# A change to a kernel

A Trainium2 kernel in raw Bass. Each change is traced through the code before it is run; then its result is given, and at the end why.

## The inputs

From the reference program:

~~~python
D_MODEL = 1024
BATCH = 1
SEQ = 256
DEPTH = 1
CHUNK = 64
Q_BLOCK = 128
A_HEADS = 8
A_HEAD_DIM = D_MODEL // 16
A_WIDTH = A_HEADS * A_HEAD_DIM
POOL_WINDOWS = (2, 4, 8, 16)
POOL_GROUPS = len(POOL_WINDOWS)
POOL_WIDTH = D_MODEL // 4
POOL_GROUP_DIM = POOL_WIDTH // POOL_GROUPS
CONV_WIDTH = D_MODEL // 4
CONV_K = 3
N_BRANCH = 3
MIX_WIDTH = A_WIDTH + POOL_WIDTH + CONV_WIDTH
D_FF = 4 * D_MODEL
RMS_EPS = 1e-6
NEG_INF = -1e30
IN_COLS = 3 * A_WIDTH + A_HEADS + POOL_WIDTH + 3 * CONV_WIDTH + N_BRANCH * D_MODEL
MIX_WIDTH_2 = D_MODEL
HEAD_DIM = 64
A_WIDTH_2 = D_MODEL // 4
B_WIDTH = D_MODEL // 2
C_WIDTH = D_MODEL // 4
A_HEADS_2 = A_WIDTH_2 // HEAD_DIM
B_HEADS = B_WIDTH // HEAD_DIM
C_GROUPS = C_WIDTH // HEAD_DIM
IN_COLS_2 = 2 * A_WIDTH_2 + 3 * B_WIDTH + 2 * C_WIDTH
CHUNK_2 = 128
MOBA_BLOCK = 256
MOBA_TOPK = 3
Q_BLK = 64
CONV_WIDTH_2 = 31
MEM_LEN = 256
X_HEADS = 4
X_HEAD_DIM = D_MODEL // X_HEADS
D_FF_2 = 4 * D_MODEL
EPS = 1e-6
def setup_inputs(seed=0):
    out = dict(first_inputs(seed))
    for name, value in second_inputs(seed + 1).items():
        if name != "x":
            out[name + "_2"] = value
    return out
def setup_inputs(seed=0):
    import zlib
    import numpy as np
    out = dict(_drawn_inputs(seed))
    spreads = {}
    factors = {'g_mix_post': 2.904,
     'g_ff_pre': 2.889,
     'g_ff_post': 3.222,
     'b_f': 64.0,
     'pool_scale': 2.904,
     'gate_ln_g_2': 14.076,
     'gate_ln_b_2': 35.165,
     'b_s_2': 25.903,
     'b_dw_2': 3.026,
     'conv_gn_b_2': 20.365,
     'conv_gn_g_2': 4.137,
     'post_ffn_g_2': 2.732}
    for name, (base, spread) in spreads.items():
        noise = np.random.default_rng([zlib.crc32(name.encode()), seed]).standard_normal(out[name].shape)
        drawn = base * np.exp(spread * noise) if base else spread * noise
        out[name] = __import__('jax').numpy.asarray(drawn.astype(out[name].dtype))
    for name, factor in factors.items():
        out[name] = (out[name] * factor).astype(out[name].dtype)
    return out
~~~

## The kernel

This version passes the check below. Parts that the changes do not touch are left out, as marked.

~~~python
from contextlib import ExitStack, contextmanager
import numpy as np
import concourse.bass as bass
import concourse.mybir as mybir
from concourse.alu_op_type import AluOpType as ALU
F32 = mybir.dt.float32
F32R = mybir.dt.float32r
ACT = mybir.ActivationFunctionType
AX = mybir.AxisListType
P = 128
D = 1024
S = 256
NT = S // P
KD = D // P
UK = 2
UN = 512
RING = 4
NEG = -1e30
EPS = 1e-6
NH, DH = 8, 64
XH, XD = 4, 256
# ... lines 22 to 27 stand in the diff
    def value(self):
        return self.n if self.turn is None else self.turn * self.per + self.n
def done(instruction, counter):
    instruction.then_inc(counter.sem, 1)
    counter.n += 1
    return (counter, counter.value())
def wait(engine, *marks):
    for counter, value in marks:
        engine.wait_ge(counter.sem, value)
# ... lines 37 to 46 left out
        c.turn, c.n = None, starts[c] + per * turns
def as_f32(ap):
    return ap.bitcast(F32)
# ... lines 50 to 52 left out
def emit(nc, t, out, ctx):
    pe, act, dve, pool, sp = nc.tensor, nc.scalar, nc.vector, nc.gpsimd, nc.sync
    def sb(name, shape, dt=F32):
        return ctx.enter_context(nc.sbuf_tensor(name, [P] + shape, dt))
# ... lines 57 to 64 left out
    h_f32 = sb("h_f32", [KD, S])
    h_hi = sb("h_hi", [KD, S], F32R)
    h_lo = sb("h_lo", [KD, S], F32R)
    br_hi = sb("branch_hi", [KD, S], F32R)
    br_lo = sb("branch_lo", [KD, S], F32R)
    mem_k = sb("mem_k", [KD, S])
    mem_v = sb("mem_v", [NT, D])
    gates = sb("gates", [3 * KD, S])
# ... lines 73 to 76 left out
    soft = sb("softmax", [2, 384])
    probT = sb("prob_T", [2, 512])
    rows = sb("post_rows", [2, D])
    rowtmp = sb("row_tmp", [D])
# ... lines 81 to 96 stand in the diff
    stats6 = sb("bn_stats", [2, 6])
    w_fl = sb("w_fl", [KD, NH])
    fl = sb("forget_logits", [NT, NH])
    logf = sb("log_f", [NT, NH])
# ... lines 101 to 103 left out
    bf_row = sb("b_f_row", [NH])
# ... lines 105 to 107 left out
    ws_T = sb("w_s_T", [4, P])
    bs_row = sb("b_s_rows", [2, P])
    ln_rows = sb("gate_ln_rows", [2, 256])
    bank = [ctx.enter_context(nc.psum_tensor(f"bank{b}", [P, UN], F32)) for b in range(8)]
# ... lines 112 to 115 left out
    used = ctx.enter_context(nc.semaphore("used"))
    ada_used = ctx.enter_context(nc.semaphore("ada_used"))
    PE, AC, VE, PO = counter("pe_done"), counter("act_done"), counter("dve_done"), counter("pool_done")
    def arrivals(name):
        c = counter(name)
        def start(engine, dst, src):
            engine.dma_start(dst, src).then_inc(c.sem, 16)
            c.n += 16
            return (c, c.n)
        return start
    def AV(ins):
        return done(ins, VE)
    def AA(ins):
        return done(ins, AC)
    def then_v(ins):
        m = done(ins, VE)
        wait(dve, m)
        return m
# ... lines 134 to 139 left out
    def load(u, slot, src):
        if not (isinstance(u, int) and u < RING):
            sp.wait_ge(lo_done, u - (RING - 1))
        sp.dma_start(raw[:, slot], src).then_inc(raw_in[slot], 16)
    def load_ada(a, src):
        u, slot = a
        if not (isinstance(u, int) and u < 2):
            sp.wait_ge(ada_used, u - 1)
        sp.dma_start(ada_raw[:, slot], src).then_inc(ada_in[slot], 16)
# ... lines 149 to 159 left out
            with sp.Fori(peel, slabs) as i:
                one(i)
        return u0 + slabs * RING
    def load_list(u0, srcs):
# ... lines 164 to 197 stand in the diff
    u = load_slabs(u, 3, w_in, ada0=4)
    u = load_slabs(u, 5, w_in, c0=1544, ada0=7)
    u = load_slabs(u, 3, w_in, c0=1544 + 5 * UN)
    u = load_slabs(u, 2, w_br)
    u = load_slabs(u, 2, t["w_out"][0])
    FF_STEPS = 8
# ... lines 204 to 224 left out
    def then_p(ins):
        m = done(ins, PO)
        wait(pool, m)
        return m
    then_p(pool.memset(ident[:, :], 0.0))
    ident_ok = then_p(pool.affine_select(out=ident[:, :], in_=ident[:, :], compare_op=ALU.not_equal, fill=1.0, base=0,
                                       pattern=[[-1, P]], channel_multiplier=1))
    ones_ok = then_p(pool.memset(ones[:, :], 1.0))
    then_p(pool.memset(upper[:, :], 1.0))
    upper_ok = then_p(pool.affine_select(out=upper[:, 0:P], in_=upper[:, 0:P], compare_op=ALU.is_ge, fill=0.0, base=0,
                                       pattern=[[1, P]], channel_multiplier=-1))
    then_p(pool.memset(mask[:, :], 0.0))
    mask_ok = then_p(pool.affine_select(out=mask[:, :], in_=mask[:, :], compare_op=ALU.is_ge, fill=8 * NEG, base=P,
                                      pattern=[[-1, S]], channel_multiplier=1))
    then_p(pool.iota(dist[:, :], pattern=[[1, S]], base=-P, channel_multiplier=-1,
                     allow_small_or_imprecise_dtypes=True))
    dist_ok = then_p(pool.affine_select(out=dist[:, :], in_=dist[:, :], compare_op=ALU.is_ge, fill=NEG, base=P,
                                      pattern=[[-1, S]], channel_multiplier=1))
# ... lines 243 to 249 left out
        wpool_in = ld_wp(pool, wpool[s:s + 64, g // 2, s:s + 64], t["w_pool"][0][g])
    iota_ok = then_p(pool.iota(cnt16[:, 2, :], pattern=[[1, 16]], base=1, channel_multiplier=0,
                               allow_small_or_imprecise_dtypes=True))
    for g, w in enumerate(WINDOWS):
# ... lines 254 to 260 stand in the diff
        a, kc = ada_sum["slab"], ada_sum["kc"]
        if a >= A_SLABS:
            return
# ... lines 264 to 272 left out
        else:
            wait(dve, ada_sum["last"])
            ins = dve.scalar_tensor_tensor(out=acc, in0=w, scalar=silu_c[:, kc:kc + 1], in1=acc,
                                           op0=ALU.mult, op1=ALU.add)
        ada_sum["last"] = AV(ins)
        if k == UK - 1:
            wait(dve, ada_sum["last"])
# ... lines 280 to 284 left out
    def split(u, slot):
        first = isinstance(u, int) and u < RING
# ... lines 287 to 291 left out
        dve.tensor_tensor(lo[:, slot], raw[:, slot], as_f32(hi[:, slot]), ALU.subtract).then_inc(lo_done, 1)
# ... lines 293 to 298 left out
    bank_free = [[] for _ in range(8)]
    def claim(*banks):
        for b in banks:
            wait(pe, *bank_free[b])
            bank_free[b] = []
    def three_passes(out_ap, a_hi, a_lo, b_hi, b_lo, start, stop, skip=False):
        pe.matmul(out_ap, a_hi, b_hi, start=start, stop=False, skip_group_check=skip)
        pe.matmul(out_ap, a_hi, b_lo, start=False, stop=False, skip_group_check=skip)
        return pe.matmul(out_ap, a_lo, b_hi, start=False, stop=stop, skip_group_check=skip)
    def unit_tokens(slot, k0, in_hi, in_lo, outs, first, last, cols=slice(0, UN), start_first=True):
# ... lines 309 to 315 left out
    def unit_features(slot, k0, in_hi, in_lo, banks, first, last, tiles=4):
        for k in range(UK):
            for f in range(tiles):
                o = banks[f // 2][:, (f % 2) * S:(f % 2) * S + S]
                fc = slice(f * P, f * P + P)
                mm = three_passes(o, hi[:, slot, k, fc], lo[:, slot, k, fc], in_hi[:, k0 + k, :], in_lo[:, k0 + k, :],
                                  first and k == 0 and f % 2 == 0, last and k == UK - 1, skip=True)
        return mm
    at = [0]
    parity = [0]
    def next_unit(kind, *args, **kw):
# ... lines 327 to 329 left out
        kind(slot, *args, **kw).then_inc(used, 1)
        at[0] += 1
        split_next()
    def used_up_to(u):
        return (UsedMark, u)
    UsedMark = Counter(used)
    def slab(kind, in_hi, in_lo, between=None, before=None):
        b0 = 2 * parity[0]
        parity[0] ^= 1
        claim(b0, b0 + 1)
        for j in range(RING):
            if before:
                before(j)
            next_unit(kind, UK * j, in_hi, in_lo, [bank[b0], bank[b0 + 1]] if kind is unit_features
                      else [bank[b0][:, :], bank[b0 + 1][:, :]], first=(j == 0), last=(j == RING - 1))
# ... lines 345 to 402 stand in the diff
        dst_hi = h_hi if dst_hi is None else dst_hi
        dst_lo = h_lo if dst_lo is None else dst_lo
        wait(dve, ready)
        then_v(dve.tensor_copy(dst_hi[:, ks, :], src[:, ks, :]))
        return AV(dve.tensor_tensor(dst_lo[:, ks, :], src[:, ks, :], as_f32(dst_hi[:, ks, :]), ALU.subtract))
    def evac_copy(b0, ready, dst):
        wait(act, ready)
        m0 = AA(act.copy(dst(0), bank[b0][:, :]))
        wait(dve, ready)
        m1 = AV(dve.tensor_copy(dst(1), bank[b0 + 1][:, :]))
        bank_free[b0], bank_free[b0 + 1] = [m0], [m1]
# ... lines 414 to 439 stand in the diff
        for s in range(n_slabs):
            for j in range(4):
                mm = pe.matmul(bank[b][:, c0 + 4 * s + j:c0 + 4 * s + j + 1], ada_acc[:, slot + s, j * P:j * P + P],
                               ones[:, 0:1], start=True, stop=True, skip_group_check=True)
        return done(mm, PE)
    def load_row(dst, name, c0=0, group=None):
        return (group or arrivals(name + "_row_in"))(act, dst, t[name][0:1, c0:c0 + D].broadcast_to([P, D]))
    def ada_row(slot, dst, gain_in):
        claim(6, 7)
        for s in range(2):
            mm = pe.matmul(bank[6 + s][:, :], ones[:, :], ada_acc[:, slot + s, :], start=True, stop=True)
        ps = done(mm, PE)
        wait(dve, ps, gain_in)
        for s in range(2):
            cs = slice(s * UN, s * UN + UN)
            added = AV(dve.tensor_tensor(dst[:, cs], dst[:, cs], bank[6 + s][:, :], ALU.add))
            wait(dve, added)
# ... lines 457 to 478 stand in the diff
    k_ok = evac_copy(b0, ps, lambda i: pair(kT, 2 * i))
    claim(4)
    wait(pe, small_in)
    for tt in range(NT):
        for k in range(KD):
            mm = pe.matmul(bank[4][:, tt * NH:tt * NH + NH], h_f32[:, k, tt * P:tt * P + P], w_fl[:, k, :],
                           start=(k == 0), stop=(k == KD - 1))
    fl_ps = done(mm, PE)
    wait(dve, fl_ps, small_in)
    for tt in range(NT):
        m = AV(dve.tensor_tensor(fl[:, tt, :], bank[4][:, tt * NH:tt * NH + NH], bf_row[:, :], ALU.add))
    wait(dve, m)
    bank_free[4] = [m]
# ... lines 492 to 502 left out
    b0, ps = slab(unit_tokens, h_hi, h_lo)
# ... lines 504 to 512 left out
    bank_free[4] = [cum_ok]
# ... lines 514 to 530 left out
        ps = done(mm, PE)
# ... lines 532 to 572 left out
        ps = done(mm, PE)
# ... lines 574 to 584 left out
        ps = done(mm, PE)
        bank_free[7] = [m1]
        return to_branch(6, slice(0, S), tile, ps)
    def to_branch(b, cols, tile, ps, scale=None, n=1):
        dst_hi = br_hi[:, tile:tile + n].rearrange("p a s -> p (a s)")
        dst_lo = br_lo[:, tile:tile + n].rearrange("p a s -> p (a s)")
        wait(act, ps)
        if scale is None:
            m = AA(act.copy(dst_hi, bank[b][:, cols]))
            wait(dve, m)
            m = AV(dve.tensor_tensor(dst_lo, bank[b][:, cols], as_f32(dst_hi), ALU.subtract))
        else:
            m = AA(act.activation(dst_hi, bank[b][:, cols], ACT.Copy, scale=scale))
            wait(dve, m)
            m = AV(dve.scalar_tensor_tensor(out=dst_lo, in0=bank[b][:, cols], scalar=scale, in1=as_f32(dst_hi),
                                            op0=ALU.mult, op1=ALU.subtract))
        bank_free[b] = [m]
        return m
# ... lines 603 to 619 left out
    att1_waits = [*q_ok, *k_ok, cum_ok, upper_ok, mask_ok]
# ... lines 621 to 626 left out
    wait(pe, ada_sum["ready"][7])
    ps_row, row0_ok = ada_row(0, gate_m_row, row_in)
    claim(4)
# ... lines 630 to 636 stand in the diff
    b0, ps = slab(unit_features, h_hi, h_lo)
    mixB_ok = evac_copy(b0, ps, lambda i: pair(mix, 4 + 2 * i))
    wait(dve, *mixA_ok, rcount_ok, pool_consts)
    pooled = soft_free = gates[:, 18:20]
    PADW = 16
    for tile in range(2):
# ... lines 643 to 645 left out
        src = pad_u[:, tile, 0:PADW + S]
        bufs = (win_a, win_b)
        for step in range(2 * tile + 2):
            shift = 2 ** step
# ... lines 650 to 656 left out
            src = dst
        for rows_, buf in ((slice(0, 64), low), (slice(64, P), src)):
            then_v(dve.tensor_tensor(pooled[rows_, tile, :], buf[rows_, PADW:PADW + S], rcount[rows_, tile, :],
                                     ALU.mult))
            pool_in = then_v(dve.tensor_tensor(pooled[rows_, tile, :], pooled[rows_, tile, :], mix[rows_, tile, :],
                                               ALU.subtract))
    claim(7)
    wait(pe, pool_in, wpool_in, wp_zero)
# ... lines 665 to 673 stand in the diff
    for tile in range(2):
# ... lines 675 to 681 stand in the diff
                then_v(dve.scalar_tensor_tensor(out=conv_y[:, tile, :], in0=pad_u[:, tile, k:k + S], scalar=wcol,
                                                in1=conv_y[:, tile, :], op0=ALU.mult, op1=ALU.add))
        conv_ok = then_v(dve.tensor_tensor(conv_y[:, tile, :], conv_y[:, tile, :], mix[:, 4 + tile, :], ALU.mult))
    conv_br = split_to_branch(conv_y, 6, 2, conv_ok)
    wait(act, conv_br)
    for s in range(6):
# ... lines 688 to 691 left out
        b0, ps = slab(unit_features, h_hi, h_lo, between=between)
# ... lines 693 to 697 left out
        if s == 1:
            assert ada_sum["slab"] == A_SLABS
            claim(4)
# ... lines 701 to 710 stand in the diff
            row_in = load_row(rowtmp[:, :], "g_ff_post", 0, ff_rows)
            _, row1_ok = ada_row(2, rows[:, 1, :], row_in)
    spare = soft_tmp = gates
    merged_ok = []
    for n in range(2):
        sets = ((0, 1), (2, 3), (4, 5)) if n == 0 else ((6, 7), (0, 1), (2, 3))
        got = []
        for br, (units, banks) in enumerate(zip(((0, 1), (2,), (3,)), sets)):
            claim(*banks)
            if n == 0:
                wait(pe, *(pair_state["branch"] if br == 0 else [pool_ok] if br == 1 else [conv_br]))
            for j in units:
                next_unit(unit_features, UK * j, br_hi, br_lo, [bank[b] for b in banks], first=(j == units[0]),
                          last=(j == units[-1]))
# ... lines 725 to 734 left out
            if br:
                for i in range(2):
                    wait(dve, got[-1])
                    acc = pair(h_f32, 4 * n + 2 * i)
                    m = AV(dve.tensor_tensor(acc, acc, pair(gates, KD * br + 4 * n + 2 * i), ALU.add))
                    got.append(m)
# ... lines 741 to 788 stand in the diff
            if isinstance(u, int) and u + RING >= UNITS:
                return
            split(u + RING, slot)
            if isinstance(u, int):
# ... lines 793 to 806 stand in the diff
                ins = dve.tensor_tensor(br_lo[:, f, :], hid[:, f, :], as_f32(br_hi[:, f, :]), ALU.subtract)
# ... lines 808 to 814 stand in the diff
                n = q // 2
# ... lines 816 to 855 stand in the diff
    k_ok = evac_copy(b0, ps, lambda i: pair(kT, 2 * i))
    b0, ps = slab(unit_tokens, h_hi, h_lo)
    v_ok = evac_copy(b0, ps, lambda i: v_tok[:, i, :])
# ... lines 859 to 864 left out
    b0, ps = slab(unit_features, h_hi, h_lo, between=att2_between(0))
# ... lines 866 to 872 left out
    for tile in range(2):
        glu = then_v(dve.tensor_tensor(pad_u[:, tile, PAD31:PAD31 + S], bank[b0][:, tile * S:tile * S + S],
                                       sig[:, tile, :], ALU.mult))
    bank_free[b0] = [glu]
# ... lines 877 to 886 stand in the diff
                                                in1=conv_y[:, tile, :], op0=ALU.mult, op1=ALU.add))
            if k == 0 and tile == 0:
                taps = [None, None]
            taps[tile] = m
    conv_done = m
    b0 = 2 * parity[0]
    parity[0] ^= 1
    claim(b0, b0 + 1)
    def unit_mixed(slot, k0, first, last):
        unit_features(slot, k0, h_hi, h_lo, [bank[b0]], first, last, tiles=2)
        return unit_tokens(slot, k0, h_hi, h_lo, [bank[b0 + 1][:, 0:S], bank[b0 + 1][:, S:2 * S]], first, last,
                           cols=slice(S, 2 * S), start_first=False)
# ... lines 899 to 902 left out
    ps = used_up_to(at[0])
# ... lines 904 to 907 left out
    bank_free[b0], bank_free[b0 + 1] = [u_ok], [v_gelu]
    wait(dve, v_gelu, small_in)
    for tt in range(NT):
# ... lines 911 to 917 stand in the diff
        then_v(dve.tensor_tensor(vg[:, tt, :], vg[:, tt, :], ln_rows[:, 0, :], ALU.mult))
        v_ln = then_v(dve.tensor_tensor(vg[:, tt, :], vg[:, tt, :], ln_rows[:, 1, :], ALU.add))
    claim(4)
    wait(pe, v_ln, wsT_ok)
    for h in range(4):
        for tt in range(NT):
            c0 = (h // 2) * S + tt * P
            mm = pe.matmul(bank[4][64 * (h % 2):64 * (h % 2) + 64, c0:c0 + P], vg[:, tt, h * 64:h * 64 + 64],
                           ws_T[:, h, :], start=True, stop=True)
    ps = done(mm, PE)
# ... lines 928 to 930 left out
        for tt in range(NT):
# ... lines 932 to 934 left out
    bank_free[4] = [m]
# ... lines 936 to 939 left out
    wait(pe, conv_done, pool_consts)
    conv2 = pair(mix, 4)
    ps = done(pe.matmul(bank[5][:, :], blockmean[:, :], conv2, start=True, stop=True), PE)
# ... lines 943 to 948 left out
    ps = done(pe.matmul(bank[5][:, :], blockmean[:, :], sq2, start=True, stop=True), PE)
    wait(dve, ps)
    m = AV(dve.tensor_scalar(sq2, bank[5][:, :], EPS, None, ALU.add))
    bank_free[5] = [m]
    wait(act, m)
    m = AA(act.activation(sq2, sq2, ACT.Sqrt))
    wait(dve, m)
    then_v(dve.reciprocal(sq2, sq2))
    m = then_v(dve.tensor_tensor(conv2, conv2, sq2, ALU.mult))
# ... lines 958 to 964 stand in the diff
    claim(0, 1, 2, 3)
    for n, k in OUT2_ORDER:
# ... lines 967 to 977 stand in the diff
        claim(b)
        wait(pe, *xq_ok[h // 2])
        for tt in range(NT):
            for c in range(2):
                mm = pe.matmul(bank[b][:, tt * S:tt * S + S], xq[:, 2 * h + c, tt * P:tt * P + P],
                               mem_k[:, 2 * h + c, :], start=(c == 0), stop=(c == 1))
        ps = done(mm, PE)
        wait(dve, ps)
        for tt in range(NT):
# ... lines 987 to 991 left out
        for tt in range(NT):
            m = AA(act.activation(pr[:, tt, :], bank[b][:, tt * S:tt * S + S], ACT.Exp, bias=negmx[:, tt:tt + 1],
                                  scale=1.0 / 16, accum_out=rsum[:, tt:tt + 1]))
        bank_free[b] = [m]
        wait(dve, m)
        then_v(dve.reciprocal(rsum[:, 0:2], rsum[:, 0:2]))
        for tt in range(NT):
            m = AV(dve.tensor_scalar(pr[:, tt, :], pr[:, tt, :], rsum[:, tt:tt + 1], None, ALU.mult))
        return m
    def xattend(h, prob_ok):
# ... lines 1002 to 1008 left out
        ps = done(mm, PE)
        wait(act, ps)
        m = AA(act.copy(probT[:, h % 2, :], bank[6][:, :]))
        bank_free[6] = [m]
        claim(7)
        wait(pe, m)
        for c in range(2):
            for kt in range(NT):
                fc = slice(h * XD + c * P, h * XD + c * P + P)
                mm = pe.matmul(bank[7][:, c * S:c * S + S], mem_v[:, kt, fc], probT[:, h % 2, kt * S:kt * S + S],
# ... lines 1019 to 1021 left out
    b0, ps = slab(unit_features, h_hi, h_lo, before=wait_chunks(h_ready))
    xq_ok = [evac_copy(b0, ps, lambda i: pair(xq, 2 * i))]
    xp = {}
# ... lines 1025 to 1031 left out
    b0, ps = slab(unit_features, h_hi, h_lo, between=between)
    xq_ok.append(evac_copy(b0, ps, lambda i: pair(xq, 4 + 2 * i)))
    xp[2] = xscores(2)
    xp["o1"] = xattend(1, xp[1])
# ... lines 1036 to 1060 stand in the diff
        "pool_scale", "conv_w", "w_branch", "w_out", "w_ff1", "w_ff2", "mem_2", "pre_mix_g_2", "w_in_2",
        "gate_ln_g_2", "gate_ln_b_2", "w_s_2", "b_s_2", "w_dw_2", "b_dw_2", "conv_gn_g_2", "conv_gn_b_2", "w_out_2",
        "post_mix_g_2", "pre_x_g_2", "mem_g_2", "w_xq_2", "w_xkv_2", "w_xo_2", "post_x_g_2", "pre_ffn_g_2",
        "w_ff1_2", "w_ff2_2", "post_ffn_g_2"]
def kernel(**inputs):
    import concourse.bacc as bacc
    from concourse.bass_utils import run_bass_kernel_spmd
    nc = bacc.Bacc("TRN2", target_bir_lowering=False, num_devices=1)
    arrays, aps = {}, {}
    for name in _INS:
        a = np.ascontiguousarray(inputs[name])
# ... lines 1072 to 1077 stand in the diff
~~~

## The check

Each version is built for the chip and then run in the instruction-level simulator with its race detector on. The run must end, and the outputs must be finite and agree with the reference within bounds. A version can fail by a data race, a semaphore race, a deadlock, NaN or inf, wrong values, a read of memory that it has not written, or a refusal by the build. The simulator fills memory that was never written with NaN and refuses most reads of bytes that still belong to an earlier tile.

## Change 1, to the kernel above

~~~diff
--- before.py
+++ after.py
@@ -22,6 +22,15 @@
 WINDOWS = (2, 4, 8, 16)
 TAPS3, TAPS31 = 3, 31
 A_SLABS = 12
+COLUMNS = (("c", 8), ("mem_g_2", 8), ("g_mix_pre", 8), ("b_ada", 48), ("g_ff_pre", 8), ("pre_mix_g_2", 8),
+           ("pre_x_g_2", 8), ("pre_ffn_g_2", 8), ("w_dw_2", 62), ("conv_w", 6), ("pool_scale", 2), ("b_dw_2", 2),
+           ("conv_gn_g_2", 2), ("conv_gn_b_2", 2))
+COL_AT = dict(zip([n for n, _ in COLUMNS], np.cumsum([0] + [k for _, k in COLUMNS]).tolist()))
+N_COLS = sum(k for _, k in COLUMNS)
+G_MEM, G_MIX, B_ADA, G_FF, G_MIX2, G_X2, G_FF2 = (COL_AT[n] for n in (
+    "mem_g_2", "g_mix_pre", "b_ada", "g_ff_pre", "pre_mix_g_2", "pre_x_g_2", "pre_ffn_g_2"))
+W_DW, W_CONV, C_POOL, C_BDW, C_GNG, C_GNB = (COL_AT[n] for n in (
+    "w_dw_2", "conv_w", "pool_scale", "b_dw_2", "conv_gn_g_2", "conv_gn_b_2"))
 class Counter:
     def __init__(self, sem):
         self.sem, self.n, self.turn, self.per = sem, 0, None, 0
@@ -81,16 +90,14 @@
     pad_u = sb("pad_u", [2, 30 + S])
     win_a = gates[:, 12:14].rearrange("p a s -> p (a s)")
     win_b = gates[:, 14:16].rearrange("p a s -> p (a s)")
-    vec_rows2 = gates[:, 18, 0:P]
-    vec_rows1 = gates[:, 19, 0:P]
     ident = sb("ident", [P])
     ones = sb("ones", [P])
     upper = sb("upper_ones", [2 * P])
     mask = sb("mask", [S])
     dist = sb("neg_dist", [S])
     blockmean = sb("block_mean", [P])
-    col1 = sb("cols1", [96])
-    col2 = sb("cols2", [76])
+    cols = sb("vector_columns", [N_COLS])
+    half = sb("minus_half", [2])
     adacol = sb("ada_cols", [32])
     silu_c = sb("silu_c", [KD])
     stat = sb("stat", [32])
@@ -164,34 +171,19 @@
         for n, src in enumerate(srcs):
             load(u0 + n, (u0 + n) % RING, src)
         return u0 + len(srcs)
-    ld_mem, ld_x = arrivals("mem_in"), arrivals("x_in")
-    memv = t["mem_2"][0].rearrange("(a p) d -> p a d", p=P)
     mem = gates[:, 8:16].rearrange("p a s -> p (a s)").rearrange("p (a d) -> p a d", a=NT)
-    mem_in = ld_mem(act, mem, memv)
-    ld_v1 = arrivals("vec1_in")
-    for r, name in ((0, "c"), (8, "mem_g_2"), (16, "g_mix_pre"), (24, "b_ada"), (72, "g_ff_pre"),
-                    (80, "pre_mix_g_2"), (88, "pre_x_g_2")):
-        src = t[name][0].rearrange("(a n) -> a n", n=P)
-        vec1_in = ld_v1(act, vec_rows1[r:r + src.shape[0], :], src)
-    x_in = ld_x(act, x[:, :, :], t["x"][0].rearrange("(a p) d -> p a d", p=P))
-    ld_v2 = arrivals("vec2_in")
-    for r, src in ((0, t["w_dw_2"][0].rearrange("k (a n) -> (k a) n", n=P)),
-                   (62, t["conv_w"][0].rearrange("k (a n) -> (k a) n", n=P)),
-                   (68, t["pool_scale"][0].rearrange("(a n) -> a n", n=P)),
-                   (70, t["b_dw_2"][0].rearrange("(a n) -> a n", n=P)),
-                   (72, t["conv_gn_g_2"][0].rearrange("(a n) -> a n", n=P)),
-                   (74, t["conv_gn_b_2"][0].rearrange("(a n) -> a n", n=P))):
-        vec2_in = ld_v2(act, vec_rows2[r:r + src.shape[0], :], src)
-    ld_ws, ld_sm = arrivals("w_s_in"), arrivals("small_in")
-    ws = gates[:, 16:18].rearrange("p a s -> p (a s)").rearrange("p (h s) -> p h s", h=4)
-    ws_in = ld_ws(act, ws, t["w_s_2"][0].rearrange("h t s -> t h s"))
-    ld_sm(act, w_fl[:, :, :], t["w_in"][0][:, 1536:1544].rearrange("(k p) n -> p k n", p=P))
-    ld_sm(act, bf_row[:, :], t["b_f"][0:1, :].broadcast_to([P, NH]))
+    cols_in = arrivals("cols_in")(act, cols[:, :], t["columns"])
+    mem_in = arrivals("mem_in")(act, mem, t["mem_2"][0].rearrange("(a p) d -> p a d", p=P))
+    x_in = arrivals("x_in")(act, x[:, :, :], t["x"][0].rearrange("(a p) d -> p a d", p=P))
+    ld_sm = arrivals("small_in")
+    ld_sm(pool, w_fl[:, :, :], t["w_in"][0][:, 3 * NH * DH:3 * NH * DH + NH].rearrange("(k p) n -> p k n", p=P))
+    ld_sm(pool, bf_row[:, :], t["b_f"][0:1, :].broadcast_to([P, NH]))
+    ld_sm(pool, ws_T[:, :, :], t["w_s_T"])
     for h in range(4):
-        small_in = ld_sm(act, bs_row[64 * (h % 2):64 * (h % 2) + 64, h // 2, :],
-                         t["b_s_2"][0][h:h + 1, :].broadcast_to([64, P]))
-    ld_sm(act, ln_rows[:, 0, :], t["gate_ln_g_2"].broadcast_to([P, 256]))
-    small_in = ld_sm(act, ln_rows[:, 1, :], t["gate_ln_b_2"].broadcast_to([P, 256]))
+        ld_sm(pool, bs_row[64 * (h % 2):64 * (h % 2) + 64, h // 2, :],
+              t["b_s_2"][0][h:h + 1, :].broadcast_to([64, P]))
+    ld_sm(pool, ln_rows[:, 0, :], t["gate_ln_g_2"].broadcast_to([P, 256]))
+    small_in = ld_sm(pool, ln_rows[:, 1, :], t["gate_ln_b_2"].broadcast_to([P, 256]))
     w_in, w_in2, w_br = t["w_in"][0], t["w_in_2"][0], t["w_branch"][0]
     GATE0 = 1544 + D
     u = load_slabs(0, 4, t["w_xkv_2"][0], ada0=0)
@@ -254,7 +246,11 @@
         s = 64 * (g % 2)
         then_p(pool.memset(rcount[s:s + 64, g // 2, 16:S], 1.0 / w))
         last = then_p(pool.tensor_scalar(cnt16[s:s + 64, g // 2, :], cnt16[s:s + 64, 2, :], float(w), None, ALU.min))
+    then_p(pool.memset(half[:, :], -0.5))
     pool_consts = then_p(pool.memset(pad_u[:, :, :], 0.0))
+    wait(pool, small_in)
+    wsT_ok = then_p(pool.affine_select(out=ws_T[:, :, :], in_=ws_T[:, :, :], compare_op=ALU.is_ge, fill=0.0, base=0,
+                                       pattern=[[0, 4], [1, P]], channel_multiplier=-1))
     split_at = [0]
     ada_sum = {"slab": 0, "kc": 0, "last": None, "free": [None] * 4, "ready": {}}
     def ada_op():
@@ -345,58 +341,60 @@
             if between:
                 between(j)
         return b0, used_up_to(at[0])
-    wait(pe, ident_ok, vec1_in)
-    mm = pe.transpose(bank[4][:, 0:96], vec_rows1[0:96, :], ident[0:96, 0:96])
-    cols1_ps = done(mm, PE)
-    wait(dve, cols1_ps)
-    cols1_ok = AV(dve.tensor_copy(col1[:, :], bank[4][:, 0:96]))
-    wait(act, cols1_ok)
-    silu_ok = AA(act.activation(silu_c[:, :], col1[:, 0:8], ACT.Silu))
-    G_MEM, G_MIX, B_ADA, G_FF, G_MIX2, G_X2 = 8, 16, 24, 72, 80, 88
-    W_DW, W_CONV, C_POOL, C_BDW, C_GNG, C_GNB = 0, 62, 68, 70, 72, 74
-    def rstd_of(sumsq, tmp, out_ap, n):
-        then = AV(dve.tensor_scalar(tmp, sumsq, 1.0 / n, EPS, ALU.mult, ALU.add))
-        wait(act, then)
-        root = AA(act.activation(tmp, tmp, ACT.Sqrt))
-        wait(dve, root)
-        return then_v(dve.reciprocal(out_ap, tmp))
+    wait(act, cols_in)
+    silu_ok = AA(act.activation(silu_c[:, :], cols[:, 0:KD], ACT.Silu))
+    def rstd_of(sumsq, tmp, out_ap, n, ready):
+        wait(pool, *ready)
+        then_p(pool.tensor_scalar(tmp, sumsq, 1.0 / n, EPS, ALU.mult, ALU.add))
+        return then_p(pool.tensor_tensor(out_ap, tmp, half[:, 0:out_ap.shape[1]], ALU.pow))
     NORM = gates[:, 0:8].rearrange("p a s -> p (a s)").rearrange("p (a d) -> p a d", a=NT)
     JUNK = gates[:, 20:24].rearrange("p a s -> p (a s)")
-    def norm_transpose(src, gain, shift, ready, wait_pe_free=()):
-        wait(act, *ready)
+    def pre_norm(src, ready):
+        normed = []
         for tt in range(NT):
+            wait(act, *ready[tt])
             sq = AA(act.activation(JUNK, src[:, tt, :], ACT.Square, accum_out=stat[:, tt:tt + 1]))
             wait(act, sq)
-        wait(dve, sq)
-        rstd_of(stat[:, 0:2], stat[:, 2:4], stat[:, 4:6], D)
-        normed = []
-        for tt in range(NT):
+            rs = rstd_of(stat[:, tt:tt + 1], stat[:, 2 + tt:3 + tt], stat[:, 4 + tt:5 + tt], D, [sq])
+            wait(dve, *ready[tt], rs)
             normed.append(AV(dve.tensor_scalar(NORM[:, tt, :], src[:, tt, :], stat[:, 4 + tt:5 + tt], None, ALU.mult)))
-        marks = []
+        return normed
+    def turn(normed):
         claim(4, 5, 6, 7)
         for tt in range(NT):
             wait(pe, normed[tt])
             for k in range(KD):
-                b = bank[4 + k // 2]
                 c0 = (k % 2) * S + tt * P
-                turned = pe.transpose(b[:, c0:c0 + P], NORM[:, tt, k * P:k * P + P], ident[:, :])
-        turned = done(turned, PE)
+                turned = pe.transpose(bank[4 + k // 2][:, c0:c0 + P], NORM[:, tt, k * P:k * P + P], ident[:, :])
+        return done(turned, PE)
+    def chunk_ps(k):
+        return bank[4 + k // 2][:, (k % 2) * S:(k % 2) * S + S]
+    def gain_and_split(turned, gain, dst_hi, dst_lo):
+        marks = []
+        wait(act, turned)
+        for b in range(KD // 2):
+            for k in (2 * b, 2 * b + 1):
+                m = AA(act.activation(dst_hi[:, k, :], chunk_ps(k), ACT.Copy, scale=gain[:, k:k + 1]))
+            wait(dve, m)
+            for k in (2 * b, 2 * b + 1):
+                m = AV(dve.scalar_tensor_tensor(out=dst_lo[:, k, :], in0=chunk_ps(k), scalar=gain[:, k:k + 1],
+                                                in1=as_f32(dst_hi[:, k, :]), op0=ALU.mult, op1=ALU.subtract))
+            bank_free[4 + b] = [m]
+            marks.append(m)
+        return lambda k: marks[k // 2]
+    def affine_and_split(turned, gain, shift, hi_free=()):
         wait(act, turned)
         wait(dve, turned)
-        f32 = [None] * KD
+        f32 = []
         for k in range(KD):
-            src_ps = bank[4 + k // 2][:, (k % 2) * S:(k % 2) * S + S]
-            bias = 0.0 if shift is None else shift[:, k:k + 1]
             if (k // 2) % 2 == 0:
-                f32[k] = AA(act.activation(h_f32[:, k, :], src_ps, ACT.Identity, bias=bias, scale=gain[:, k:k + 1]))
-            elif shift is None:
-                f32[k] = AV(dve.tensor_scalar(h_f32[:, k, :], src_ps, gain[:, k:k + 1], None, ALU.mult))
+                f32.append(AA(act.activation(h_f32[:, k, :], chunk_ps(k), ACT.Identity, bias=shift[:, k:k + 1],
+                                             scale=gain[:, k:k + 1])))
             else:
-                f32[k] = AV(dve.tensor_scalar(h_f32[:, k, :], src_ps, gain[:, k:k + 1], shift[:, k:k + 1],
-                                              ALU.mult, ALU.add))
+                f32.append(AV(dve.tensor_scalar(h_f32[:, k, :], chunk_ps(k), gain[:, k:k + 1], shift[:, k:k + 1],
+                                                ALU.mult, ALU.add)))
             bank_free[4 + k // 2] = [f32[k]]
-        for k in range(0, KD, 2):
-            marks.append(split_act(slice(k, k + 2), f32[k + 1]))
+        marks = [split_act(slice(k, k + 2), f32[k + 1]) for k in range(0, KD, 2)]
         return lambda k: marks[k // 2]
     def split_act(ks, ready, src=None, dst_hi=None, dst_lo=None):
         src = h_f32 if src is None else src
@@ -414,26 +412,25 @@
         return [m0, m1]
     def pair(buf, k):
         return buf[:, k:k + 2].rearrange("p a s -> p (a s)")
-    m_ready = norm_transpose(mem, col1[:, G_MEM:G_MEM + KD], None, [mem_in, cols1_ok])
+    wait(act, cols_in)
+    wait(dve, cols_in)
+    wait(pool, pool_consts)
+    wait(pe, ident_ok)
+    turned = turn(pre_norm(mem, [[mem_in], [mem_in]]))
+    m_ready = gain_and_split(turned, cols[:, G_MEM:G_MEM + KD], br_hi, br_lo)
     wait(dve, silu_ok)
     for _ in range(RING):
         split_next()
     def wait_chunks(ready_of):
         return lambda j: wait(pe, ready_of(UK * j))
+    x_normed = None
     for n in range(2):
-        b0, ps = slab(unit_features, h_hi, h_lo, before=wait_chunks(m_ready) if n == 0 else None)
+        b0, ps = slab(unit_features, br_hi, br_lo, before=wait_chunks(m_ready) if n == 0 else None)
         evac_copy(b0, ps, lambda i: pair(mem_k, 4 * n + 2 * i))
-    claim(4, 5)
-    wait(pe, vec2_in, ws_in)
-    mm = pe.transpose(bank[4][:, 0:76], vec_rows2[0:76, :], ident[0:76, 0:76])
-    for h in range(4):
-        mm = pe.transpose(bank[5][:, h * P:h * P + P], ws[:, h, :], ident[:, :])
-    ps = done(mm, PE)
-    wait(dve, ps, upper_ok)
-    cols2_ok = AV(dve.tensor_copy(col2[:, :], bank[4][:, 0:76]))
-    for h in range(4):
-        wsT_ok = AV(dve.tensor_tensor(ws_T[:, h, :], bank[5][:, h * P:h * P + P], upper[:, 0:P], ALU.mult))
-    bank_free[4], bank_free[5] = [cols2_ok], [wsT_ok]
+        if n == 0:
+            x_normed = pre_norm(x, [[x_in], [x_in]])
+        else:
+            x_turned = turn(x_normed)
     wait(dve, pool_consts)
     rcount_ok = AV(dve.reciprocal(rcount[:, :, 0:16], cnt16[:, 0:2, :]))
     def ada_columns(slot, n_slabs, b, c0):
@@ -457,22 +454,23 @@
             bank_free[6 + s] = [added]
             m = AV(dve.tensor_tensor(dst[:, cs], dst[:, cs], rowtmp[:, cs], ALU.mult))
         return ps, m
-    b0, ps = slab(unit_tokens, h_hi, h_lo)
+    b0, ps = slab(unit_tokens, br_hi, br_lo)
     evac_copy(b0, ps, lambda i: mem_v[:, i, 0:UN])
     assert ada_sum["slab"] == 4
-    claim(4)
     wait(pe, ada_sum["ready"][3])
-    ps = ada_columns(0, 4, 4, 0)
+    b_col = 2 * parity[0]
+    claim(b_col)
+    ps = ada_columns(0, 4, b_col, 0)
     ada_sum["free"] = [ps] * 4
     wait(dve, ps)
-    then_v(dve.tensor_tensor(adacol[:, 0:16], bank[4][:, 0:16], col1[:, B_ADA:B_ADA + 16], ALU.add))
-    bank_free[4] = [(VE, VE.n)]
+    m = then_v(dve.tensor_tensor(adacol[:, 0:16], bank[b_col][:, 0:16], cols[:, B_ADA:B_ADA + 16], ALU.add))
+    bank_free[b_col] = [m]
     mixcols = then_v(dve.scalar_tensor_tensor(out=adacol[:, 8:16], in0=adacol[:, 8:16], scalar=1.0,
-                                              in1=col1[:, G_MIX:G_MIX + KD], op0=ALU.add, op1=ALU.mult))
+                                              in1=cols[:, G_MIX:G_MIX + KD], op0=ALU.add, op1=ALU.mult))
     wait(act, mixcols)
-    b0, ps = slab(unit_tokens, h_hi, h_lo)
+    h_ready = affine_and_split(x_turned, adacol[:, 8:16], adacol[:, 0:8])
+    b0, ps = slab(unit_tokens, br_hi, br_lo)
     evac_copy(b0, ps, lambda i: mem_v[:, i, UN:2 * UN])
-    h_ready = norm_transpose(x, adacol[:, 8:16], adacol[:, 0:8], [x_in])
     b0, ps = slab(unit_features, h_hi, h_lo, before=wait_chunks(h_ready))
     q_ok = evac_copy(b0, ps, lambda i: pair(qT, 2 * i))
     b0, ps = slab(unit_features, h_hi, h_lo)
@@ -630,7 +628,7 @@
     ps = ada_columns(2, 2, 4, 0)
     ada_sum["free"] = [ps] * 4
     wait(dve, ps)
-    m = AV(dve.tensor_tensor(adacol[:, 16:24], bank[4][:, 0:8], col1[:, B_ADA + 24:B_ADA + 32], ALU.add))
+    m = AV(dve.tensor_tensor(adacol[:, 16:24], bank[4][:, 0:8], cols[:, B_ADA + 24:B_ADA + 32], ALU.add))
     bank_free[4] = [m]
     b0, ps = slab(unit_features, h_hi, h_lo)
     mixA_ok = evac_copy(b0, ps, lambda i: pair(mix, 2 * i))
@@ -665,9 +663,8 @@
     for tile in range(2):
         mm = pe.matmul(bank[7][:, tile * S:tile * S + S], wpool[:, tile, :], pooled[:, tile, :], start=True, stop=True)
     ps = done(mm, PE)
-    wait(dve, cols2_ok)
     for tile in range(2):
-        pool_ok = to_branch(7, slice(tile * S, tile * S + S), 4 + tile, ps, scale=col2[:, C_POOL + tile:C_POOL + tile + 1])
+        pool_ok = to_branch(7, slice(tile * S, tile * S + S), 4 + tile, ps, scale=cols[:, C_POOL + tile:C_POOL + tile + 1])
         wait(act, pool_ok)
     wait(dve, *mixB_ok)
     conv_y = gates[:, 16:18]
@@ -675,7 +672,7 @@
         then_v(dve.memset(pad_u[:, tile, 0:TAPS3 - 1], 0.0))
         then_v(dve.tensor_tensor(pad_u[:, tile, TAPS3 - 1:TAPS3 - 1 + S], mix[:, 6 + tile, :], mix[:, 2 + tile, :], ALU.mult))
         for k in range(TAPS3):
-            wcol = col2[:, W_CONV + 2 * k + tile:W_CONV + 2 * k + tile + 1]
+            wcol = cols[:, W_CONV + 2 * k + tile:W_CONV + 2 * k + tile + 1]
             if k == 0:
                 then_v(dve.tensor_scalar(conv_y[:, tile, :], pad_u[:, tile, 0:S], wcol, None, ALU.mult))
             else:
@@ -701,10 +698,10 @@
             wait(pe, ada_sum["ready"][A_SLABS - 1])
             ps = ada_columns(0, 2, 4, 0)
             wait(dve, ps)
-            m = then_v(dve.tensor_tensor(adacol[:, 24:32], bank[4][:, 0:8], col1[:, B_ADA + 32:B_ADA + 40], ALU.add))
+            m = then_v(dve.tensor_tensor(adacol[:, 24:32], bank[4][:, 0:8], cols[:, B_ADA + 32:B_ADA + 40], ALU.add))
             bank_free[4] = [m]
             ffcols = then_v(dve.scalar_tensor_tensor(out=adacol[:, 24:32], in0=adacol[:, 24:32], scalar=1.0,
-                                                     in1=col1[:, G_FF:G_FF + KD], op0=ALU.add, op1=ALU.mult))
+                                                     in1=cols[:, G_FF:G_FF + KD], op0=ALU.add, op1=ALU.mult))
             wait(act, row0_ok)
             ff_rows = arrivals("ff_rows_in")
             load_row(rows[:, 1, :], "b_ada", 5 * D, ff_rows)
@@ -741,48 +738,44 @@
         for i in range(2):
             merged_ok.append(split_act(slice(4 * n + 2 * i, 4 * n + 2 * i + 2), got[-1]))
     parity[0] = 0
-    def post_norm(banks, ps, row, row_ok):
+    def post_half(n, banks, ps, row, row_ok):
         wait(act, ps)
+        wait(dve, row_ok)
         for tt in range(NT):
-            for n in range(2):
-                i = 20 + 2 * tt + n
-                sq = AA(act.activation(JUNK[:, 0:UN], bank[banks[n][tt]][:, :], ACT.Square,
-                                       accum_out=stat[:, i:i + 1]))
-                wait(act, sq)
-        wait(dve, sq, row_ok)
+            i = 20 + 2 * tt + n
+            sq = AA(act.activation(JUNK[:, tt * UN:tt * UN + UN], bank[banks[tt]][:, :], ACT.Square,
+                                   accum_out=stat[:, i:i + 1]))
+            wait(act, sq)
+            wait(dve, sq)
+            cs = slice(n * UN, n * UN + UN)
+            m = AV(dve.tensor_tensor(NORM[:, tt, cs], bank[banks[tt]][:, :], row[:, cs], ALU.mult))
+            bank_free[banks[tt]] = [m]
+        return sq, m
+    def post_sum(sq, scaled):
         sums = stat[:, 20:24].rearrange("p (a b) -> p a b", b=2)
-        then_v(dve.tensor_tensor(stat[:, 24:26], sums[:, :, 0], sums[:, :, 1], ALU.add))
-        rstd_of(stat[:, 24:26], stat[:, 26:28], stat[:, 28:30], D)
-        for tt in range(NT):
-            for n in range(2):
-                b, cs = banks[n][tt], slice(n * UN, n * UN + UN)
-                m = AV(dve.scalar_tensor_tensor(out=NORM[:, tt, cs], in0=bank[b][:, :], scalar=stat[:, 28 + tt:29 + tt],
-                                                in1=row[:, cs], op0=ALU.mult, op1=ALU.mult))
-                bank_free[b] = [m]
-            wait(dve, m)
-            m = AV(dve.tensor_tensor(x[:, tt, :], x[:, tt, :], NORM[:, tt, :], ALU.add))
-        return m
-    def out_projection(in_hi, in_lo, before=None):
-        banks = []
+        wait(pool, sq)
+        then_p(pool.tensor_tensor(stat[:, 24:26], sums[:, :, 0], sums[:, :, 1], ALU.add))
+        rs = rstd_of(stat[:, 24:26], stat[:, 26:28], stat[:, 28:30], D, [])
+        wait(dve, scaled, rs)
+        return [[AV(dve.scalar_tensor_tensor(out=x[:, tt, :], in0=NORM[:, tt, :], scalar=stat[:, 28 + tt:29 + tt],
+                                             in1=x[:, tt, :], op0=ALU.mult, op1=ALU.add))] for tt in range(NT)]
+    def out_projection(in_hi, in_lo, row, row_ok, before=None):
         for n in range(2):
             b0, ps = slab(unit_tokens, in_hi, in_lo, before=before if n == 0 else None)
-            banks.append((b0, b0 + 1))
-        return banks, ps
-    banks, ps = out_projection(h_hi, h_lo, before=lambda j: wait(pe, merged_ok[j]))
-    x_ok = post_norm(banks, ps, rows[:, 0, :], row0_ok)
+            half_done = post_half(n, (b0, b0 + 1), ps, row, row_ok)
+        return post_sum(*half_done)
+    x_ok = out_projection(h_hi, h_lo, rows[:, 0, :], row0_ok, before=lambda j: wait(pe, merged_ok[j]))
     def feed_forward(name, ready_of, row, row_ok):
         made = counter(name + "_made")
         first_used = at[0]
         hid = h_f32[:, 0:4]
         split_f = counter(name + "_relu")
-        def w1_slab(j, u, before=None):
+        def w1_slab(u, before=None):
             for q in range(RING):
                 pe.wait_ge(lo_done, u + (q + 1))
                 if before:
                     before(q)
-                if q == 0 and not isinstance(j, int):
-                    pass
-                unit_features(q, UK * q, h_hi, h_lo, [bank[0], bank[1]] , first=(q == 0),
+                unit_features(q, UK * q, h_hi, h_lo, [bank[0], bank[1]], first=(q == 0),
                               last=(q == RING - 1)).then_inc(used, 1)
                 split_ahead(u + q, q)
         def split_ahead(u, slot):
@@ -793,14 +786,18 @@
                 split_at[0] = u + RING + 1
         def take_hidden(j, u_end):
             act.wait_ge(used, u_end)
-            act.wait_ge(made.sem, j)
+            if not (isinstance(j, int) and j == 0):
+                act.wait_ge(made.sem, j)
             for i in range(2):
                 act.activation(pair(hid, 2 * i), bank[i][:, :], ACT.Relu).then_inc(split_f.sem, 1)
-        def square_hidden(j, w2_end):
             for i in range(2):
                 dve.wait_ge(split_f.sem, j * 2 + (i + 1))
-                r, f = pair(hid, 2 * i), slice(2 * i, 2 * i + 2)
-                then_v(dve.tensor_tensor(r, r, r, ALU.mult))
+                r = pair(hid, 2 * i)
+                m = AV(dve.tensor_tensor(r, r, r, ALU.mult))
+            wait(dve, m)
+        def split_hidden(w2_end):
+            for i in range(2):
+                f = slice(2 * i, 2 * i + 2)
                 if i == 0 and w2_end is not None:
                     dve.wait_ge(used, w2_end)
                 then_v(dve.tensor_copy(br_hi[:, f, :], hid[:, f, :]))
@@ -808,7 +805,7 @@
                 m = AV(ins)
             wait(dve, m)
             dve.sem_inc(made.sem, 1)
-        def w2_step(j, u, first, last):
+        def w2_step(j, u, first, last, after=None):
             pe.wait_ge(made.sem, j + 1)
             for q in range(RING):
                 pe.wait_ge(lo_done, u + (q + 1))
@@ -816,40 +813,45 @@
                 unit_tokens(q, UK * (q % 2), br_hi, br_lo, [bank[4 + 2 * n][:, :], bank[5 + 2 * n][:, :]],
                             first=first and q % 2 == 0, last=last and q % 2 == 1).then_inc(used, 1)
                 split_ahead(u + q, q)
+                if after:
+                    after(q)
         u = at[0]
         assert u % RING == 0
         claim(0, 1, 4, 5, 6, 7)
-        w1_slab(0, u, before=lambda q: wait(pe, ready_of(UK * q)))
+        w1_slab(u, before=lambda q: wait(pe, ready_of(UK * q)))
         take_hidden(0, u + RING)
-        square_hidden(0, None)
+        split_hidden(None)
         u += RING
         def step(i, u, first):
             pe.wait_ge(split_f.sem, i * 2 + 2)
-            w1_slab(1, u)
+            w1_slab(u)
+            take_hidden(i + 1, u + RING)
             w2_step(i, u + RING, first, False)
-            take_hidden(i + 1, u + RING)
-            square_hidden(i + 1, u + 2 * RING)
+            split_hidden(u + 2 * RING)
         step(0, u, True)
         u += 2 * RING
         with loop(nc, FF_STEPS - 2, {VE: VE_PER_STEP}) as i:
             step(i + 1, i * (2 * RING) + u, False)
         u += (FF_STEPS - 2) * 2 * RING
         split_at[0] = u + RING
-        w2_step(FF_STEPS - 1, u, False, True)
+        half_done = []
+        def after(q):
+            if q % 2:
+                n = q // 2
+                half_done.append(post_half(n, (4 + 2 * n, 5 + 2 * n), used_up_to(u + q + 1), row, row_ok))
+        w2_step(FF_STEPS - 1, u, False, True, after)
         at[0] = u + RING
         bank_free[0] = bank_free[1] = [(split_f, 2 * FF_STEPS)]
         parity[0] = 0
-        return [(4, 5), (6, 7)], used_up_to(at[0])
+        return post_sum(*half_done[1])
     VE_PER_STEP = 6
     wait(act, ffcols)
-    h_ready = norm_transpose(x, adacol[:, 24:32], adacol[:, 16:24], [x_ok])
-    banks, ps = feed_forward("ff1", h_ready, rows[:, 1, :], row1_ok)
-    wait(act, x_ok)
+    h_ready = affine_and_split(turn(pre_norm(x, x_ok)), adacol[:, 24:32], adacol[:, 16:24])
     row_post_mix = load_row(rows[:, 0, :], "post_mix_g_2")
-    x_ok = post_norm(banks, ps, rows[:, 1, :], row1_ok)
-    wait(act, x_ok)
+    x_ok = feed_forward("ff1", h_ready, rows[:, 1, :], row1_ok)
+    wait(act, *x_ok[1])
     row_post_x = load_row(rows[:, 1, :], "post_x_g_2")
-    h_ready = norm_transpose(x, col1[:, G_MIX2:G_MIX2 + KD], None, [x_ok])
+    h_ready = gain_and_split(turn(pre_norm(x, x_ok)), cols[:, G_MIX2:G_MIX2 + KD], h_hi, h_lo)
     b0, ps = slab(unit_features, h_hi, h_lo, before=wait_chunks(h_ready))
     q_ok = evac_copy(b0, ps, lambda i: pair(qT, 2 * i))
     b0, ps = slab(unit_features, h_hi, h_lo)
@@ -877,10 +879,10 @@
     conv_y = mix[:, 4:6]
     for k in range(TAPS31):
         for tile in range(2):
-            wcol = col2[:, W_DW + 2 * k + tile:W_DW + 2 * k + tile + 1]
+            wcol = cols[:, W_DW + 2 * k + tile:W_DW + 2 * k + tile + 1]
             if k == 0:
                 m = AV(dve.tensor_scalar(conv_y[:, tile, :], pad_u[:, tile, 0:S], wcol,
-                                         col2[:, C_BDW + tile:C_BDW + tile + 1], ALU.mult, ALU.add))
+                                         cols[:, C_BDW + tile:C_BDW + tile + 1], ALU.mult, ALU.add))
             else:
                 wait(dve, taps[tile])
                 m = AV(dve.scalar_tensor_tensor(out=conv_y[:, tile, :], in0=pad_u[:, tile, k:k + S], scalar=wcol,
@@ -911,7 +913,8 @@
         then_v(dve.bn_stats(stats6[:, tt, :], vg[:, tt, :]))
         then_v(dve.bn_aggr(stat[:, 2 * tt:2 * tt + 2], stats6[:, tt, :]))
     var = stat[:, 0:4].rearrange("p (a b) -> p a b", b=2)[:, :, 1]
-    rstd_of(var, stat[:, 4:6], stat[:, 6:8], 1)
+    rs = rstd_of(var, stat[:, 4:6], stat[:, 6:8], 1, [(VE, VE.n)])
+    wait(dve, rs)
     for tt in range(NT):
         then_v(dve.tensor_scalar(vg[:, tt, :], vg[:, tt, :], stat[:, 2 * tt:2 * tt + 1], stat[:, 6 + tt:7 + tt],
                                  ALU.subtract, ALU.mult))
@@ -958,7 +961,7 @@
     wait(act, m)
     for tile in range(2):
         m = AA(act.activation(conv_y[:, tile, :], conv_y[:, tile, :], ACT.Silu,
-                              bias=col2[:, C_GNB + tile:C_GNB + tile + 1], scale=col2[:, C_GNG + tile:C_GNG + tile + 1]))
+                              bias=cols[:, C_GNB + tile:C_GNB + tile + 1], scale=cols[:, C_GNG + tile:C_GNG + tile + 1]))
     yc_ok = split_to_branch(conv_y, 6, 2, m)
     tiles_of = {0: 4, 1: 0, 2: 2, 3: 6}
     ready2 = {0: [ya_ok], 1: pair_state["branch"][0:2], 2: pair_state["branch"][2:4], 3: [yc_ok]}
@@ -967,11 +970,13 @@
         wait(pe, *ready2[k])
         next_unit(unit_tokens, tiles_of[k], br_hi, br_lo, [bank[2 * n][:, :], bank[2 * n + 1][:, :]],
                   first=(k == 1), last=(k == 3))
+        if k == 3:
+            half_done = post_half(n, (2 * n, 2 * n + 1), used_up_to(at[0]), rows[:, 0, :], row_post_mix)
     parity[0] = 0
-    x_ok = post_norm([(0, 1), (2, 3)], used_up_to(at[0]), rows[:, 0, :], row_post_mix)
-    wait(act, x_ok)
+    x_ok = post_sum(*half_done)
+    wait(act, *x_ok[1])
     row_post_ff = load_row(rows[:, 0, :], "post_ffn_g_2")
-    h_ready = norm_transpose(x, col1[:, G_X2:G_X2 + KD], None, [x_ok])
+    h_ready = gain_and_split(turn(pre_norm(x, x_ok)), cols[:, G_X2:G_X2 + KD], h_hi, h_lo)
     xq = mix
     def xscores(h):
         b = 4 + h % 2
@@ -1036,25 +1041,13 @@
     xp[3] = xscores(3)
     xp["o2"] = xattend(2, xp[2])
     xp["o3"] = xattend(3, xp[3])
-    banks, ps = out_projection(br_hi, br_lo, before=lambda j: wait(pe, xp[f"o{j}"]))
-    x_ok = post_norm(banks, ps, rows[:, 1, :], row_post_x)
-    G_FF2 = None
-    ld_g = arrivals("pre_ffn_in")
-    wait(act, cols1_ok)
-    pre_in = ld_g(act, vec_rows1[0:8, :], t["pre_ffn_g_2"][0].rearrange("(a n) -> a n", n=P))
-    claim(4)
-    wait(pe, pre_in)
-    ps = done(pe.transpose(bank[4][:, 0:8], vec_rows1[0:8, :], ident[0:8, 0:8]), PE)
-    wait(dve, ps)
-    m = AV(dve.tensor_copy(col1[:, 0:8], bank[4][:, 0:8]))
-    bank_free[4] = [m]
-    wait(act, m)
-    h_ready = norm_transpose(x, col1[:, 0:8], None, [x_ok])
-    banks, ps = feed_forward("ff2", h_ready, rows[:, 0, :], row_post_ff)
-    x_ok = post_norm(banks, ps, rows[:, 0, :], row_post_ff)
+    x_ok = out_projection(br_hi, br_lo, rows[:, 1, :], row_post_x, before=lambda j: wait(pe, xp[f"o{j}"]))
+    h_ready = gain_and_split(turn(pre_norm(x, x_ok)), cols[:, G_FF2:G_FF2 + KD], h_hi, h_lo)
+    x_ok = feed_forward("ff2", h_ready, rows[:, 0, :], row_post_ff)
     ld_out = arrivals("out_done")
-    wait(sp, x_ok)
-    out_done = ld_out(sp, out[0].rearrange("(a p) d -> p a d", p=P), x[:, :, :])
+    for tt in range(NT):
+        wait(sp, *x_ok[tt])
+        out_done = ld_out(sp, out[0][tt * P:tt * P + P, :], x[:, tt, :])
     wait(sp, out_done)
     assert at[0] == UNITS and split_at[0] == UNITS, (at, split_at, UNITS)
 _INS = ["x", "c", "w_ada", "b_ada", "g_mix_pre", "g_mix_post", "g_ff_pre", "g_ff_post", "w_in", "b_f", "w_pool",
@@ -1072,6 +1065,12 @@
         arrays[f"in_{name}"] = a
         aps[name] = nc.dram_tensor(f"in_{name}", a.shape, mybir.dt.from_np(a.dtype), kind="ExternalInput").ap()
     out = nc.dram_tensor("out", (1, S, D), F32, kind="ExternalOutput").ap()
+    packed = {"columns": np.ascontiguousarray(np.concatenate([np.asarray(inputs[n]).reshape(-1, P)
+                                                              for n, _ in COLUMNS]).T),
+              "w_s_T": np.ascontiguousarray(np.asarray(inputs["w_s_2"])[0].transpose(2, 0, 1))}
+    for name, a in packed.items():
+        arrays[f"in_{name}"] = a
+        aps[name] = nc.dram_tensor(f"in_{name}", a.shape, F32, kind="ExternalInput").ap()
     build(nc, aps, out)
     r = run_bass_kernel_spmd(nc, [arrays], core_ids=[0])
     return r.results[0]["out"]
~~~

### Trace

1. The hunks, in order.
 - Constants: `COLUMNS`, `COL_AT`, `N_COLS` and offsets at module level.
 - Buffers: `vec_rows1/2`, `col1`, `col2` go; `cols` [180] and `half` [2] come.
 - Loads: one packed `columns` DMA. The small loads move to the Pool queue, with `ws_T` loaded directly.
 - Pool setup: `half` memset and an `affine_select` on `ws_T`.
 - Norms: `norm_transpose` becomes `pre_norm`, `turn`, `gain_and_split`, `affine_and_split`; the reciprocal root goes to Pool with `pow`.
 - Start: memory norm goes to `br_hi/br_lo`, x is turned early into banks 4-7, ada columns go to `b_col`.
 - Column reads are renamed `cols`. `post_norm` splits into `post_half` and `post_sum`.
 - Feed-forward: `take_hidden` precedes `w2_step`; `split_hidden` follows; `after` hook.
 - Tail: `G_FF2` from `cols`, two output DMAs, host packing.

2. Packed columns. Counts 8+8+8+48+8+8+8+8 = 104, then 62, 6, 2, 2, 2, 2 = 180. `w_dw_2` reshaped to (-1,128) gives rows 2k+a, as `W_DW + 2 * k + tile` reads. The transpose puts 128 on partitions. `aps` receives `columns` and `w_s_T` before `build(nc, aps, out)`. The sizes of these SBUF tensors grow by 728-688 = 40 bytes per partition. ACT and DVE both `wait(..., cols_in)` before their first column use, which replaces the removed `cols2_ok` wait. The name `cols` is a parameter of `to_branch`, but `scale=cols[:, C_POOL + ...]` is evaluated by the caller, where it is the buffer.

3. Is the `ws_T` mask right? Host `transpose(2, 0, 1)` gives (s, h, t). The select keeps t - s >= 0, the same triangle as `upper[:, 0:P]`. Pool waits on `small_in`, whose value is the total of all loads on that semaphore, so no partial count can release it. The reader does `wait(pe, v_ln, wsT_ok)`. Closed.

4. Pool root. `tensor_scalar` gives sum/n + EPS, `then_p` waits, then `tensor_tensor(..., half[:, 0:width], ALU.pow)`. All operands are SBUF, so the GpSimd ban on PSUM holds no danger. The `then_p` waits also meet the Trainium skill's GPSIMD warning that consecutive Pool instructions are no barrier between cores. `half` is memset before `pool_consts`. Widths are 1 in `pre_norm` and 2 in `post_sum` and for `var`. Whether the builder accepts `pow` on Pool `tensor_tensor` is not something the Trainium skill says; this remains a risk. The value is positive, so no NaN arises.

5. `stat` reuse. The x `pre_norm` has Pool overwrite `stat[:, 4+tt]`, which DVE read for mem. Pool waits for `sq` on ACT; ACT earlier waited `turned` in `gain_and_split`; PE waited `normed[tt]`. The old read is finished. ACT's overwrite of `stat[:, tt]` is ordered after Pool's read by the same chain. DVE's NORM rewrite comes after its waits on ACT marks that themselves follow `turned`.

6. Memory slabs and banks.
 - Slab 0 has b0=0, slab 1 b0=2, mem_v first half b0=0, leaving parity 1 and `b_col`=2.
 - `claim(2)` waits for the slab 1 evacuation. `bank_free[2] = [m]` is then claimed by the next slab at b0=2.
 - `turn(x_normed)` claims 4-7, whose marks are the last DVE reads in `gain_and_split`; that DVE read waited for ACT's read of the same bank, so both readers are covered.
 - After `turn`, `bank_free[4..7]` is empty. Can anyone claim bank 4 before `affine_and_split`? The old `claim(4)` for ada columns would have, but it is now `b_col`. The intervening slabs use banks 0-3. Closed.

7. Waits that went with removed blocks. DVE no longer waits `upper_ok`, and PE no longer waits `vec1_in`. Later PE readers of `ones` and `upper` might have leaned on those. PE now waits `normed`, which waits Pool's `pow`, issued after `pool_consts` and all those fills. Ordering is stronger.

8. `gain_and_split` in PSUM. For b=0 ACT reads k=0,1 of bank 4; DVE waits the second mark, then reads bank 4 while ACT moves to bank 5. No shared bank. The PE waits `marks[k // 2]`, and `ready_of(UK * j)` is `marks[j]`, covering chunks 2j and 2j+1. Overwriting `br_hi` later in attention follows PE marks issued after the mem_v slabs; matmuls complete in program order per the Trainium skill's TensorE page.

9. `affine_and_split`. Each bank's two chunks belong to one engine, so `bank_free[...] = [f32[k]]` holds the later read. `h_f32` writes for ff1 follow `turned`, which follows DVE's `x_ok` and thus the merge splits. Closed.

10. `post_half`. Banks for n=0: ACT squares bank 0, DVE waits `sq`, multiplies from bank 0 while ACT squares bank 1. The next slab writes banks 2,3. No collision. NORM and JUNK lie in `gates`: does the first out projection begin while gates are still read? ACT waits `used`, all four units having waited `merged_ok[0..3]`, each after `got[-1]`. In the second projection, k=3 is last for either n, so its `used` mark follows `ready2` of every k. `OUT2_ORDER` is left out, but the flags `first=(k == 1), last=(k == 3)` of the passing code suggest this. JUNK regions reused by ACT are separated by `wait(act, sq)`.

11. `post_sum`. Columns 20+2tt+n match `sums` (a=tt, b=n). Pool waits the last `sq`, which on ACT's counter covers the earlier ones. DVE waits `scaled` and `rs`; scaling by row before the root is algebraically the same. x and NORM are both SBUF operands starting at partition 0.

12. Feed-forward counts.
 - Prologue: relu(0) raises `split_f` to 2, squares wait 1 and 2, `split_hidden` makes `made`=1.
 - Trip i=0: PE waits `split_f`>=2, runs w1; `take_hidden(1)` waits `made`>=1 and raises `split_f` to 4; w2 waits `made`>=1; `split_hidden` waits `used`>=u+8, then `made`=2.
 - Trip 3: `split_f`>=8, `made`>=4, ends `split_f`=10, `made`=5.
 - Trip i=6: `made`>=7, ends at `split_f`=16, `made`=8; final w2 waits 8.
 Does relu overwrite `hid` still being split? No: `act.wait_ge(made.sem, j)` follows the final subtraction. `br_hi` is guarded by `used`. DVE marks per trip: 2 squares, 2 copies, 2 subtractions = 6 = `VE_PER_STEP`. Splits in w2 precede the `split_hidden` wait on `used`, and those w2 units need the previous `made` and, through `lo_done`, splits issued earlier in w1, so no cycle forms.

13. Final `after`. q=1 ends banks 4,5 with `used` at u+2; q=3 ends 6,7 at u+4. `n = q // 2` agrees. Here u is a Python integer. While ACT/DVE read 4,5, PE writes 6,7. NORM's previous PE reads are behind `turned`.

14. Rows. `post_mix_g_2` into row 0 is issued after ACT waited `x_ok` in `pre_norm`, beyond the last read of row 0. ff1 uses row 1, reloaded after `wait(act, *x_ok[1])`. Output: two DMAs share one semaphore, but only the full 32 is waited. Closed.

15. `pre_norm(x, x_ok)`: DVE overwrites NORM tt=0 after waiting `x_ok[0]`, the op that read it. Closed.

16. No fault was found. The riskiest new access is the early x transpose parked in banks 4-7, closed by `b_col = 2 * parity[0]` and `wait(dve, turned)`. The remaining doubt is the legality of `ALU.pow` on Pool and names in omitted lines. The forecast is a pass.

Verdict before the run: it passes the check (chance of passing: 82 in 100).

### Result

The version passed the check.

## Why change 1 passed

A near version failed with a data race:

~~~text
RaceCondition: Single-core race (core 0)
WRITE(h_f32) without proper synchronization with prior op READ(h_f32) which is DVE instruction #387, but this WRITE is only synchronized with DVE instructions through #383.
Prior Instruction I-4236 : DVE TensorTensor wait:S[dve_done]>=302 out=[dt.float32r@branch_lo_set:[[2048, 128], [1, 512]]] in=[dt.float32@h_f32_set:[[2048, 128], [1, 512]], dt.float32@branch_hi_set:[[2048, 128], [1, 512]]] op=AluOpType.subtract  update:S[dve_done]++1
[cut]
~~~

From that version to this one:

~~~diff
--- before.py
+++ after.py
@@ -787,5 +787,5 @@
         def take_hidden(j, u_end):
             act.wait_ge(used, u_end)
-            if not isinstance(j, int):
+            if not (isinstance(j, int) and j == 0):
                 act.wait_ge(made.sem, j)
             for i in range(2):
~~~

The likeliest place to break is the second hidden block of the feed-forward. The change moves `take_hidden(i + 1, u + RING)` ahead of `w2_step`, so its Relu reuses `hid = h_f32[:, 0:4]` while DVE may still be splitting the previous block. Before these w1 matmuls PE waits for the earlier Relus, `pe.wait_ge(split_f.sem, i * 2 + 2)`, and for the weight splits through `lo_done`, which for block 1 were issued on DVE before the hidden split. ACT's wait on `used` covers the w1 matmuls and what they waited for. None of these covers the hidden split. The order comes from `act.wait_ge(made.sem, j)`, since `dve.sem_inc(made.sem, 1)` follows `wait(dve, m)` on the last subtraction.

The near version skipped that wait for every Python integer. `step(0, u, True)` calls `take_hidden(1, ...)`, so block 1 lost it; looped steps pass a non-integer and kept it. The message names the prior read, a DVE subtract from `h_f32` into `branch_lo`, 512 elements per partition, as in `br_lo[:, f, :], hid[:, f, :]`. The write was synchronized only through DVE #383, short of #387. The writer is not printed; it is likely the ACT Relu.

The passing line skips only j = 0, whose wait at value 0 would order nothing: there, w1 already waited for `ready_of`, and `used` carries that on. The deciding rule, that an overwrite must be ordered after earlier reads on another engine, comes from the message and the code.

The trace in hindsight. Step 12 decided it: for block 1 it has "`take_hidden(1)` waits `made`>=1" and closes the overwrite of `hid` with `act.wait_ge(made.sem, j)`, the wait the near version lacked. It did not treat j = 0, which skips that line. Step 16 ranked the x transpose parked in banks 4-7 as riskiest, while the near failure lay in step 12's place. Step 10 infers `OUT2_ORDER` from left-out lines. The pass settles step 4's doubt for this build and simulator: `ALU.pow` on Pool was accepted and the values agreed. A chip run of it was not run.

To carry over. When a reorder lets one engine refill a buffer earlier, check the wait on the last reader for the peeled integer trips as well as the looped ones, and see which trips an `isinstance` guard exempts.
